# A change to a kernel

A Trainium2 kernel in raw Bass. Each change is traced through the code before it is run; then its result is given, and at the end why.

## The inputs

From the reference program:

~~~python
D_MODEL = 1024
BATCH = 1
SEQ = 512
DEPTH = 1
SB_HEADS = 8
SB_HEAD_DIM = 64
SB_WIDTH = SB_HEADS * SB_HEAD_DIM
SB_BLOCK = 128
GLA_HEADS = 4
GLA_DK = 64
GLA_DV = 128
GLA_KW = GLA_HEADS * GLA_DK
GLA_VW = GLA_HEADS * GLA_DV
GLA_RANK = 16
GLA_TAU = 16.0
GLA_CHUNK = 64
D_FF = 2816
CONV_WIDTH = 3
EPS = 1e-6
IN_SIZES = (SB_WIDTH, SB_WIDTH, SB_WIDTH,
            GLA_KW, GLA_KW, GLA_VW, GLA_VW,
            GLA_RANK,
            D_MODEL, D_MODEL)
IN_TOTAL = sum(IN_SIZES)
DEPTH_2 = 2
N_MIXERS = 2
N_A_LAYERS = (DEPTH_2 + 1) // 2
N_B_LAYERS = DEPTH_2 // 2
CHUNK = 128
GATE_WIDTH = D_MODEL
GATE_GROUPS = 8
GATE_GROUP_DIM = GATE_WIDTH // GATE_GROUPS
WINDOW_DILATIONS = ((128, 1), (512, 4), (2048, 16))
N_DIL_GROUPS = len(WINDOW_DILATIONS)
ATT_HEADS = 8
HEAD_DIM = 64
ATT_WIDTH = ATT_HEADS * HEAD_DIM
N_BUCKETS = 32
MAX_EXACT = N_BUCKETS // 2
REL_MAX_DISTANCE = max(w for w, _ in WINDOW_DILATIONS)
D_FF_2 = 4 * D_MODEL
NEG_INF = -1e30
def setup_inputs(seed=0):
    out = dict(first_inputs(seed))
    for name, value in second_inputs(seed + 1).items():
        if name != "x":
            out[name + "_2"] = value
    return out
def setup_inputs(seed=0):
    import zlib
    import numpy as np
    out = dict(_drawn_inputs(seed))
    spreads = {}
    factors = {'b_gate': 8.0,
     'b_alpha': 2.968,
     'gla_norm_g': 6.777,
     'norm_ffn_g': 3.176,
     'conv_b': 8.0,
     'a_ln_g_2': 2.889,
     'a_ln_b_2': 7.053}
    for name, (base, spread) in spreads.items():
        noise = np.random.default_rng([zlib.crc32(name.encode()), seed]).standard_normal(out[name].shape)
        drawn = base * np.exp(spread * noise) if base else spread * noise
        out[name] = __import__('jax').numpy.asarray(drawn.astype(out[name].dtype))
    for name, factor in factors.items():
        out[name] = (out[name] * factor).astype(out[name].dtype)
    return out
~~~

## The kernel

This version passes the check below. Parts that the changes do not touch are left out, as marked.

~~~python
import math
from contextlib import ExitStack
import numpy as np
import concourse.bass as bass
from concourse import mybir
F32 = mybir.dt.float32
F32R = mybir.dt.float32r
ALU = mybir.AluOpType
ACT = mybir.ActivationFunctionType
AX = mybir.AxisListType.X
P = 128
T = 512
# ... lines 13 to 15 left out
NT = T // P
# ... lines 17 to 19 left out
SLOTS = 4
LOOK = SLOTS - 1
UT = 8
DH = 64
VG = 128
GCH = 64
# ... lines 26 to 65 left out
R0 = {}
# ... lines 67 to 69 left out
    R0[_name] = _n
# ... lines 71 to 84 left out
START_HALVES = slice(0, UT * P // 2), slice(UT * P // 2, UT * P)
# ... lines 86 to 93 left out
CGU_BANKS = (6, 7)
SPATIAL_BEHIND = {3: (0,), 4: (1, 2), 5: (3, 4), 6: (5, 6), 7: (7,)}
CO = {0: 0, 1: 512, 3: 896, 2: 1024}
# ... lines 97 to 103 stand in the diff
LOGITS_AT, TURN_AT, SUMS_AT = {}, {}, {}
V_TURN_AT, V_SPLIT_AT = {}, {}
RESCALE_AT, WEIGHTS_AT = {}, {}
for _p in range(4):
    _d, _l = TICKS * (9 * _p + 6) - 1, TICKS * (9 * _p + 9)
    for _s in range(4):
        _n = 8 * _p + _s
        LOGITS_AT[_d + 3 * _s], TURN_AT[_d + 3 * _s + 2], SUMS_AT[_d + 3 * _s + 5] = _n, _n, _n
        _n += 4
        if _p < 3:
            LOGITS_AT[_l + 5 * _s + 1], TURN_AT[_l + 5 * _s + 3], SUMS_AT[_l + 5 * _s + 5] = _n, _n, _n
        else:
            LOGITS_AT[_l + (-2, -1, 1, 2)[_s]], TURN_AT[_l + (0, 1, 3, 4)[_s]], SUMS_AT[_l + 2 + _s] = _n, _n, _n
    for _o in range(3):
        _k = TICKS * (9 * _p + 3 * (_o + 1))
        V_TURN_AT[_k + (1 if _k < TICKS * DIL_UNITS else 0)] = 3 * _p + _o
        V_SPLIT_AT[_k + (2 if _k < TICKS * DIL_UNITS else 0)] = 3 * _p + _o
    RESCALE_AT[_l + (18 if _p < 3 else 4)] = _p
    WEIGHTS_AT[_l + (19 if _p < 3 else 5)] = _p
PAIRED = STEPS - 4
MULTIPLIED_AT = {}
for _t, _n in LOGITS_AT.items():
    if _n >= PAIRED:
# ... lines 127 to 133 stand in the diff
OUT_LO_AT = {149: 0, 150: 1}
PART_BANKS = {4: 7, 5: 3, 6: 4, 7: 5}
LAST_PARTS = (0, 1, 4, 5, 2, 6, 3, 7)
# ... lines 137 to 141 left out
LAST_TICK = TICKS * DIL_UNITS + KD + 1
HEAD_ROWS = slice(0, 64), slice(64, 128)
def step_of(n):
    return n // 8, n // 4 % 2, n % 4
def at(base, i=None, step=0):
    return base if i is None else i * step + base
class Chain:
    def __init__(self, eng, sem):
        self.eng, self.sem, self.n, self.i, self.step = eng, sem, 0, None, 0
    def __call__(self, ins):
        self.n += 1
        ins.then_inc(self.sem, 1)
        self.eng.wait_ge(self.sem, at(self.n, self.i, self.step))
# ... lines 155 to 161 left out
def build(nc, wst, gaw, xT, prm, cst, wup, wsT, bs, rb, onehot, fdram, out):
    es = ExitStack()
    with es:
        def sb(name, shape, dt=F32, st=es):
            return st.enter_context(nc.sbuf_tensor(name, shape, dt))
        def sem(name):
            return es.enter_context(nc.semaphore(name))
# ... lines 169 to 176 left out
        ident, ones = con[:, 0, :], con[:, 1, :]
# ... lines 178 to 188 left out
        PS = es.enter_context(nc.psum_tensor("ps", [P, 8 * T], F32))
        def bank(b, n=1):
            return PS[:, b * T:(b + n) * T]
# ... lines 192 to 235 left out
        with ExitStack() as m:
# ... lines 237 to 240 left out
            vt = sb("vt", [P, NT, D], F32, m)
            vr = sb("vr", [P, 2, NT, D], F32R, m)
# ... lines 243 to 246 left out
            st6 = sb("st6", [P, NT, 2, 6], F32, m)
            mv = sb("mv", [P, NT, 4], F32, m)
        with ExitStack() as m:
            mh = sb("mh", [P, 2, 16, T], F32R, m)
# ... lines 251 to 266 stand in the diff
            bias_b = sb("bias_b", [P, 4, LOGIT], F32, m)
            dp = sb("dp", [P, 2, 2, 256], F32, m)
            dpt = sb("dpt", [P, 2, 2, 512], F32R, m)
            fsb = dp[0:8, :, :, :].rearrange("p a b c -> p (a b c)")
            with ExitStack() as m2:
                ohs = sb("ohs", [97, 24 + 4 * 256], F32, m2)
            ohr = dpt[0:97, 0, :, :].rearrange("p a c -> p (a c)")
            rbr = dpt[0:97, 1, 0, 0:P]
            oro = sb("oro", [P, 2, T], F32R, m)
            orr = [oro, orm[:, 0, :, :], orm[:, 1, :, :], dqk[:, 1, 0:2, :]]
        def ga_weights(k=None):
            both = whi[:, SLOTS - 1, :].rearrange("p (k c) -> p k c", c=P)
            return both if k is None else both[:, k, :]
# ... lines 280 to 303 left out
        def half_cols(half):
            return slice(half * T // 2, (half + 1) * T // 2)
        def half_bank(half):
            return bank((A0["down11"] + KD - 1 + half) % 2)[:, 0:T // 2]
        def half_tiles(half):
            return range(half * NT // 2, (half + 1) * NT // 2)
        def mixed_halves(g):
            return bank(2 + 2 * (g % 2), 2).rearrange("p (t h c) -> p t h c", h=2, c=P)
        def out_pair(j):
            return orr[j][:, 0, :], orr[j][:, 1, :]
        def step_bank(n):
            return bank(4 + n % 2).rearrange("p (x c) -> p x c", x=2)
        def logit_half(n):
# ... lines 317 to 334 stand in the diff
        s_hi = sem("unit_hi_done")
        s_split = sem("unit_split_done")
        s_unit = sem("unit_multiplied")
# ... lines 338 to 361 left out
        s_r = sem("operand_split_done")
# ... lines 363 to 423 left out
        s_bmm = sem("bias_rows_multiplied")
        s_bdv = sem("bias_rows_copied")
        s_dqk = sem("dilated_qk_split")
# ... lines 427 to 445 stand in the diff
        s_perm = sem("dilated_rows_permuted")
        s_out = sem("out_stored")
        s_fin = sem("out_ready")
# ... lines 449 to 458 left out
        def mm3_heads(pe, heads, first, done=()):
            for i, (a, b) in enumerate(((0, 0), (1, 0), (0, 1))):
                for x, (o, w, v) in enumerate(heads):
                    ins = pe.matmul(o, w[a], v[b], start=first and i == 0, stop=i == 2, skip_group_check=True)
# ... lines 463 to 495 left out
        def _(pe):
# ... lines 497 to 622 left out
            def outputs(p, q):
                if q < 2:
                    pe.wait_ge(s_gdv, 8 * p + 5 + q)
                    for t in range(NT):
                        c = slice(t * P, (t + 1) * P)
                        both = gla_out(q)[:, t, :, :]
                        pe.matmul(both, gtok[:, 2 + 2 * q, c], gatr[:, 2 * q:2 * q + 2, c], start=t % 2 == 0, stop=False,
                                  skip_group_check=True)
                        pe.matmul(both[:, 0, :], gtok[:, 3 + 2 * q, c], gatr[:, 2 * q, c], start=False, stop=True, skip_group_check=True)
                for n in range(1, 8) if q == 3 else ():
                    c = slice(n * GCH, (n + 1) * GCH)
                    half = slice((n % 2) * GCH, (n % 2 + 1) * GCH)
                    for x, r in enumerate(HEAD_ROWS):
                        pe.matmul(gla_out(x)[:, n // 2, :, half], gstr[r, 0, n, :], gqk[r, 0:2, c], start=False, stop=False,
                                  skip_group_check=True)
                    for x, r in enumerate(HEAD_ROWS):
                        ins = pe.matmul(gla_out(x)[:, n // 2, 0, half], gstr[r, 1, n, :], gqk[r, 0, c], start=False, stop=True,
                                        skip_group_check=True)
# ... lines 641 to 675 left out
            def branch(n, count=1):
                if n == 1:
                    pe.wait_ge(s_sbk, 8)
                for j in range(n - 1, n - 1 + count):
                    order = (2, 0, 1, 3) if j == 0 else range(4)
                    def tile(k):
                        if j == 0:
                            pe.wait_ge(s_r, R0["ogla"] + order.index(k) + 1)
# ... lines 684 to 751 left out
            pe.wait_ge(s_r, R0["y"])
# ... lines 753 to 771 left out
            def positions_mixed(g):
                if g == 0:
                    pe.wait_ge(s_r, R0["ug"])
# ... lines 775 to 779 left out
                for t in range(NT):
                    both = mixed_halves(g)[:, t, :, :]
# ... lines 782 to 874 left out
            def logits(n):
                p, part, t = step_of(n)
                if n % 4 == 0:
                    pe.wait_ge(s_dqk, 6 * p + (6 if part else 4))
                if n % 2 == 0 and n or n > PAIRED:
                    pe.wait_ge(s_dad, n)
                rows = [slice(0, 64), slice(64, 128)]
                if part:
                    c = slice(T - (t + 1) * P, T - t * P)
                    k0 = (t - 1) * P if t else 0
                    blocks = [(2, c, slice(k0, (t + 1) * P), slice(0 if t else P, 2 * P))]
                else:
                    blocks = [(o, slice((3 - t) * P, (4 - t) * P), slice(t * P, (t + 1) * P), slice(o * P, (o + 1) * P)) for o in range(2)]
                for i, (o, q, k, c) in enumerate(blocks):
                    for a, b in ((0, 2), (1, 2), (0, 3)):
                        for x, r in enumerate(rows):
                            ins = pe.matmul(logit_half(n)[:, x, c], dqk[r, o, a, q], dqk[r, o, b, k],
                                            start=n % 2 == 0 and i == 0 and (a, b) == (0, 2), stop=b == 3, skip_group_check=True)
                ins.then_inc(s_dlo, 1)
            def turned(n):
                pe.wait_ge(s_dac, n + 1)
                if n >= 2:
                    pe.wait_ge(s_dsp, n - 1)
                for x in range(2):
                    for j in range(first_col(n) // P, 2):
                        c = slice(j * P, (j + 1) * P)
                        ins = pe.transpose(step_bank(n)[:, x, c], dp[:, n % 2, x, c], ident)
                ins.then_inc(s_dtr, 1)
            def sums(n):
                p, part, t = step_of(n)
                pe.wait_ge(s_dsp, n + 1)
# ... lines 906 to 930 stand in the diff
                ins.then_inc(s_dtv, 1)
            def out_part(m):
                if m == 0:
                    pe.wait_ge(s_r, R0["dilo"] + 3)
                if m < 4:
                    acc_wait(A0["dilout"] + m)
                if m == 4:
                    pe.wait_ge(s_dvs, 12)
                if m == 5:
                    pe.wait_ge(s_dad, STEPS)
                if m == 6:
                    pe.wait_ge(s_dsp, STEPS)
                for k in range(3):
# ... lines 944 to 946 left out
                    ins = mm3(pe, part_bank(m), w_tile(u % SLOTS, f), out_pair(k), k == 0, k == 2 and m < 4)
                    if f == UT - 1:
# ... lines 949 to 958 stand in the diff
                if tick in TURN_AT:
                    turned(TURN_AT[tick])
# ... lines 961 to 977 stand in the diff
                dense(U0["dil"] + k, A0["dil"] + k, full(1), xs, tick=lambda q: attend(TICKS * k + q), **own)
                if k == 0:
                    norm("down01")
            for tick in range(TICKS * 36, LAST_TICK):
                attend(tick)
            pe.wait_ge(s_r, R0["up10"])
            u = U0["dilout"] + 3
            unit_ready(u)
            for m in LAST_PARTS:
                if m < 4:
                    acc_wait(A0["dilout"] + 4 + m)
                ins = mm3(pe, part_bank(m), w_tile(u % SLOTS, m), out_pair(3), m < 4, True)
# ... lines 990 to 1016 left out
        def _(act):
            chain = Chain(act, s_ach)
            def hi(u, i=None, s=0):
# ... lines 1020 to 1025 left out
                act.activation(whi[:, n % SLOTS, :], raw[:, n % 2, :], ACT.Copy).then_inc(s_hi, 1)
# ... lines 1027 to 1036 left out
            def rms(name):
                act.wait_ge(s_nmm, N0[name] + 1)
                act.activation(rtmp[:, :], bank(7), ACT.Sqrt, bias=eps[:, 0:1], scale=1.0 / D).then_inc(s_nsq, 1)
# ... lines 1040 to 1054 left out
            for what, m in START_ORDER:
                if what == "ga":
                    act.wait_ge(s_gld, 16)
                    act.wait_ge(s_gaz, 1)
                    act.activation(ga_weights()[:, :, 0:GA], gaf[:, :, :], ACT.Copy).then_inc(s_gah, 1)
                elif what == "x":
# ... lines 1061 to 1063 left out
                    act.activation(xhi[:, m, :], h[:, m, :], ACT.Copy, scale=par[:, 8 * G_MIX + m:8 * G_MIX + m + 1]).then_inc(s_xhi, 1)
                else:
                    c = START_HALVES[what == "second"]
                    act.wait_ge(s_raw[m] if what == "second" else s_fld[m], 16)
                    act.activation(whi[:, m, c], raw[:, m, c], ACT.Copy).then_inc(s_hi if what == "second" else s_fhi, 1)
# ... lines 1069 to 1077 left out
            for what, p in GLA_PLAN:
# ... lines 1079 to 1081 left out
                elif what == "decay":
# ... lines 1083 to 1088 left out
                    act.activation(gt[:, 1, :], gt[:, 1, :], ACT.Ln, bias=1.0).then_inc(s_gad, 1)
                elif (what, p) == ("turn", 0):
# ... lines 1091 to 1094 left out
                    act.activation(gar[4 * GA:6 * GA, :], ga[:, :], ACT.Copy).then_inc(s_gah, 1)
                elif what == "cumulate":
# ... lines 1097 to 1101 left out
                    act.activation(gt[:, 6, :], gt[:, 3, :], ACT.Exp, scale=1 / TAU).then_inc(s_gad, 1)
                elif what == "norms":
                    for x in range(2):
# ... lines 1105 to 1107 left out
                        act.activation(grm[:, x, :], bank(5 + x), ACT.Sqrt, bias=eps[:, 0:1], scale=1.0 / VG).then_inc(s_gac, 1)
                if before == "outputs":
                    for x in range(2):
                        act.wait_ge(s_gpe, 11 * p_before + 8 + x)
                        act.activation(o_gla[:, 2 * p_before + x, :].rearrange("p (t c) -> p t c", c=P), gla_out(x)[:, :, 0, :],
                                       ACT.Copy).then_inc(s_goc, 1)
# ... lines 1114 to 1116 left out
            def outputs_swapped(p):
# ... lines 1118 to 1121 left out
                act.activation(swapped[DH:P, :], products_bank(p, 1)[0:DH, :], ACT.Copy).then_inc(s_swp, 1)
            def weights_hi(p, x):
                act.wait_ge(s_spe, 6 * p + 4 + x)
                act.activation(weights_pair(x)[0], turned_bank(p, x)[:, 0:CW], ACT.Copy).then_inc(s_swh, 1)
# ... lines 1126 to 1150 left out
            for j in range(KD):
# ... lines 1152 to 1155 left out
                for m in range(2):
                    f = 2 * j + m
                    g, b = (gate(KD + f), 1) if j < 4 else (gate(f - KD), 0)
                    act.activation(g, g, ACT.Sigmoid,
                                   bias=par[:, 8 * (G_BG + b) + f % KD:8 * (G_BG + b) + f % KD + 1]).then_inc(s_sig, 1)
# ... lines 1161 to 1164 left out
            act.activation(par[:, 8 * G_C1:8 * G_C1 + KD], par[:, 8 * G_C1:8 * G_C1 + KD], ACT.Sqrt, bias=eps[:, 0:1]).then_inc(s_gnc, 1)
# ... lines 1166 to 1172 left out
            with act.Fori(0, 2, 1) as i:
                for m in range(4):
# ... lines 1175 to 1180 left out
                    act.activation(xhi[:, k, :], h[:, k, :], ACT.Copy, scale=gain(G_X1)).then_inc(s_xhi, 1)
# ... lines 1182 to 1188 left out
            for n, e in enumerate((eps2, eps)):
                act.activation(rtk[:, NT * n:NT * n + NT], bank(7)[:, NT * n:NT * n + NT], ACT.Sqrt, bias=e[:, 0:1], scale=1.0 / D).then_inc(s_ctr, 1)
# ... lines 1191 to 1200 left out
            def v_hi(t):
                act.wait_ge(s_lnd, t + 1)
                act.activation(vr[:, 0, t, :], vt[:, t, :], ACT.Copy).then_inc(s_vhi, 1)
# ... lines 1204 to 1208 left out
            act.activation(mv[:, :, 2], mv[:, :, 1], ACT.Sqrt, bias=eps[:, 0:1]).then_inc(s_lns, 1)
# ... lines 1210 to 1214 left out
            def gated_hi(g):
                act.wait_ge(s_grw, g + 1)
                act.activation(ugh[:, g, :], rtm[:, g % 2, :], ACT.Copy).then_inc(s_uhi, 1)
# ... lines 1218 to 1231 left out
            def mlp(layer, g):
                for half in range(2):
# ... lines 1234 to 1258 left out
                    else:
# ... lines 1260 to 1268 left out
                        def last_rms(half):
                            t = half_tiles(half)
                            act.wait_ge(s_nmm, N0["down11"] + 1 + half)
                            act.activation(rtok[:, t[0]:t[-1] + 1], bank(7)[:, t[0]:t[-1] + 1], ACT.Sqrt, bias=eps[:, 0:1],
# ... lines 1273 to 1280 left out
            def factors(p):
                act.wait_ge(s_min, p + 1)
                for k in (1, 2):
                    ins = act.activation(cAB[:, k, :, p, :], cAB[:, k, :, p, :], ACT.Exp)
                ins.then_inc(s_mex, 1)
            def attend(tick):
                if tick in OUT_HI_AT:
                    hi(U0["dilout"] + OUT_HI_AT[tick])
# ... lines 1289 to 1295 stand in the diff
                    act.wait_ge(s_dtr, n + 1)
                    if n >= 2:
                        act.wait_ge(s_dpv, n - 1)
                    hi3 = dpt[:, n % 2, 0, :].rearrange("p (x c) -> p x c", x=2)
# ... lines 1300 to 1314 stand in the diff
            for k in range(36):
                hi(U0["dil"] + k)
                for q in range(TICKS):
                    attend(TICKS * k + q)
            for tick in range(TICKS * 36, LAST_TICK):
# ... lines 1320 to 1330 left out
        def _(dve):
# ... lines 1332 to 1351 left out
            def split(hi_, lo_, src, sem_=None):
                chain(dve.tensor_copy(hi_, src))
                ins = dve.tensor_tensor(lo_, src, hi_.bitcast(F32), ALU.subtract)
                if sem_ is None:
                    chain(ins)
                else:
                    ins.then_inc(sem_, 1)
            def residual(name, turns, nu, ng, g, own=None):
                u, a = U0[name], A0[name]
                step = nu // ng
                def group(m, b, i=None):
# ... lines 1363 to 1366 left out
                    dve.tensor_tensor(hm, hm, bank(b), ALU.add).then_inc(s_free, 1)
# ... lines 1368 to 1375 left out
            def rows(u, a, dst, i=None, us=0, b=None):
                dve.wait_ge(s_unit, at(u + 1, i, us))
                dve.tensor_tensor(dst, bank(a % 2 if b is None else b), rbc[:, :], ALU.mult).then_inc(s_free, 1)
            dve.memset(sq[:, :, :], 0.0).then_inc(s_wz, 1)
            dve.wait_ge(s_par, 16)
            def first_sum(m):
                dve.wait_ge(s_sqd, m + 1)
                if m == 1:
                    dve.tensor_tensor(ssum[:, :], sq8[:, 0, :], sq8[:, 1, :], ALU.add).then_inc(s_ss, 2)
                else:
                    dve.wait_ge(s_ss, m)
                    dve.tensor_tensor(ssum[:, :], ssum[:, :], sq8[:, m, :], ALU.add).then_inc(s_ss, 1)
# ... lines 1388 to 1412 left out
            dve.tensor_tensor(ga[:, :], bank(GA_BANK)[0:2 * GA, :], rbc[0:2 * GA, :], ALU.mult).then_inc(s_free, 1)
            def normed(f):
# ... lines 1415 to 1417 left out
                dve.scalar_tensor_tensor(o, o, par[:, C_GG + f:C_GG + f + 1], grm[:, f % 2, :], ALU.mult, ALU.mult).then_inc(s_gdn, 1)
# ... lines 1419 to 1427 left out
            for what, p in DVE_GLA_PLAN:
# ... lines 1429 to 1439 left out
                elif what == "cumulate":
# ... lines 1441 to 1447 left out
                    dve.tensor_tensor_scan(cum, smask[:, :], gt[:, 0, :], 0.0, ALU.mult, ALU.add).then_inc(s_gdc, 1)
                    dve.wait_ge(s_gdc, 3 * p + 1)
                    c3 = cum.rearrange("p (n c) -> p n c", c=GCH)
                    lastc = c3[:, :, GCH - 1:GCH].to_broadcast([P, 8, GCH])
                    dve.tensor_tensor(gt[:, 3, :].rearrange("p (n c) -> p n c", c=GCH), lastc, c3, ALU.subtract).then_inc(s_gdc, 1)
                elif what == "scale":
# ... lines 1454 to 1459 left out
                    dve.tensor_tensor(gt[:, 7, :], gf[:, 1, :], gt[:, 6, :], ALU.mult).then_inc(s_gdc, 1)
# ... lines 1461 to 1492 left out
            def qk(u, a, p, which=(0, 1), ahead=True):
                for j in which:
# ... lines 1495 to 1500 left out
                    dve.scalar_tensor_tensor(dst, bank((a + j) % 2), DH ** -0.5 if j == 0 else 1.0, rbc[:, :], ALU.mult,
                                             ALU.mult).then_inc(s_free, 1)
# ... lines 1503 to 1520 left out
            for p in range(4):
# ... lines 1522 to 1534 left out
                def broken(x):
# ... lines 1536 to 1540 left out
                    dve.tensor_tensor(b[:, 0:CW - 1], b[:, 0:CW - 1], k[:, 1:CW], ALU.mult).then_inc(s_swt, 1)
# ... lines 1542 to 1580 left out
            for j in range(KD):
# ... lines 1582 to 1591 left out
                for m in range(2):
# ... lines 1593 to 1595 left out
                    dve.tensor_tensor(g, g, bank(BRANCH_BANKS[a % 4]), ALU.mult).then_inc(s_free, 1)
# ... lines 1597 to 1607 left out
            dve.tensor_tensor(par[:, 8 * G_C1:8 * G_C1 + KD], g_fin, g_fin, ALU.mult).then_inc(s_gns, 1)
# ... lines 1609 to 1612 left out
            def hidden_tile(m, i=None):
# ... lines 1614 to 1623 left out
                dve.scalar_tensor_tensor(t, apad[:, 0:T], tap(0), t, ALU.mult, ALU.add).then_inc(s_cv, 1)
# ... lines 1625 to 1648 left out
            def statistics(f, t):
                dve.wait_ge(s_cac, NT * f + t + 1)
                chain(dve.bn_stats(st6[:, t, f, :], vt[:, t, f * T:(f + 1) * T]))
            def first_block_normed(m):
                dve.scalar_tensor_tensor(h[:, m, :], h[:, m, :], par[:, 8 * G_FIN + m:8 * G_FIN + m + 1], bank(6),
                                         ALU.mult, ALU.mult).then_inc(s_h2, 1)
# ... lines 1655 to 1675 left out
            def layer_norm(t):
                v = vt[:, t, :]
                dve.tensor_scalar(v, v, mv[:, t, 0:1], mv[:, t, 3:4], ALU.subtract, ALU.mult).then_inc(s_lnd, 1)
            def v_lo(t):
                dve.wait_ge(s_vhi, t + 1)
                dve.tensor_tensor(vr[:, 1, t, :], vt[:, t, :], vr[:, 0, t, :].bitcast(F32), ALU.subtract).then_inc(s_r, 1)
# ... lines 1682 to 1684 left out
            def gated(g):
                dve.wait_ge(s_spa, g + 1)
                dve.wait_ge(s_bs2, 1)
                if g >= 2:
                    dve.wait_ge(s_r, R0["ug"] + g - 1)
# ... lines 1690 to 1694 left out
                dve.scalar_tensor_tensor(m4, halves[:, :, 0, :], gain, m4, ALU.mult, ALU.add).then_inc(s_sgv, 1)
                dve.wait_ge(s_sgv, g + 1)
                dve.wait_ge(s_gu, g + 1)
                dve.tensor_tensor(rtm[:, g % 2, :], uf[:, g, :], rtm[:, g % 2, :], ALU.mult).then_inc(s_grw, 1)
            def gated_lo(g):
                dve.wait_ge(s_uhi, g + 1)
                dve.tensor_tensor(ugl[:, g, :], rtm[:, g % 2, :], ugh[:, g, :].bitcast(F32), ALU.subtract).then_inc(s_r, 1)
# ... lines 1702 to 1724 left out
            def mlp(layer, g):
                for half in range(2):
                    up, dn = f"up{layer}{half}", f"down{layer}{half}"
                    k0 = 32 * layer + 16 * half
                    def up_out(m, acc, i=None):
                        dve.wait_ge(s_unit, at(U0[up] + m + 1, i, 4))
                        dve.scalar_tensor_tensor(mr[:, m % 2, :], acc, 0.0, rbc[:, :], ALU.max, ALU.mult).then_inc(s_free, 1)
# ... lines 1732 to 1775 left out
                    else:
                        for m in range(KD - 1):
# ... lines 1778 to 1781 left out
                            dve.tensor_tensor(hm, hm, bank((A0[dn] + m) % 2), ALU.add).then_inc(s_free, 1)
# ... lines 1783 to 1790 left out
            def out_of_bank(k):
# ... lines 1792 to 1803 left out
                dve.scalar_tensor_tensor(back, acc, DH ** -0.5 if j == 0 else 1.0, r, ALU.mult,
                                         ALU.mult).then_inc(s_free, 1)
                dve.wait_ge(s_free, a + 1)
                if p and j == 0:
                    dve.wait_ge(s_dlo, 8 * p - (4 if o < 2 else 0))
                split(dqk[:, o, 2 * j, :], dqk[:, o, 2 * j + 1, :], dst, s_dqk)
# ... lines 1810 to 1835 stand in the diff
                elif m != LAST_PARTS[-1]:
                    dve.wait_ge(s_dop, 4 + LAST_PARTS.index(m) + 1)
                else:
                    dve.wait_ge(s_unit, U0["dilout"] + 4)
# ... lines 1840 to 1850 stand in the diff
                dve.wait_ge(s_dhi, n + 1)
                dve.tensor_tensor(lo3[:, :, c0:], step_bank(n)[:, :, c0:], hi3[:, :, c0:].bitcast(F32),
# ... lines 1853 to 1859 stand in the diff
                dve.wait_ge(s_dlo, bank_logits_done(n))
                if n >= 2:
                    dve.wait_ge(s_dac, n - 1)
# ... lines 1863 to 1869 stand in the diff
                if PART_AT.get(tick - 1, 4) < 4:
# ... lines 1871 to 1878 stand in the diff
                    probs_lo(TURN_AT[tick])
                if tick in V_SPLIT_AT:
                    v = V_SPLIT_AT[tick]
# ... lines 1882 to 1890 stand in the diff
                    weights(WEIGHTS_AT[tick])
            dve.wait_ge(s_bld, 128)
            for tick in range(LAST_TICK):
                k, q = tick // TICKS, tick % TICKS
# ... lines 1895 to 1897 left out
                if q == 1 and k < 36:
                    lo(U0["dil"] + k)
                attend(tick)
# ... lines 1901 to 1907 stand in the diff
                if m < KD - 1:
                    add_part(m + 1, 1)
                x_lo(m, X0["dilout"] + m, G_MLP2 + 1)
# ... lines 1911 to 1917 left out
            def last_add(half):
                hm = h[:, KD - 1, half_cols(half)]
                dve.wait_ge(s_half, half + 1)
                dve.tensor_tensor(hm, hm, half_bank(half), ALU.add).then_inc(s_free, 1)
# ... lines 1922 to 1925 left out
            def last_normed(half, tiles):
                c = half_cols(half)
                dve.wait_ge(s_rbb, half + 1)
                for m in tiles:
                    dve.scalar_tensor_tensor(h[:, m, c], h[:, m, c], par[:, 8 * G_FIN2 + m:8 * G_FIN2 + m + 1], bank(6)[:, c],
                                             ALU.mult, ALU.mult).then_inc(s_fin, 1)
# ... lines 1932 to 1939 left out
        def _(pool):
# ... lines 1941 to 1968 left out
            for p in range(4):
                for x in range(2):
                    pool.wait_ge(s_sbk, 2 * p + x + 1)
                    for j in range(NT):
                        d = stick_and_keep(x, slice(ZO[j] + P * j, ZO[j] + P * j + P))
# ... lines 1974 to 1976 left out
            for f in range(KD):
                pool.wait_ge(s_free, A0["branch"] + KD + f + 1)
                if f >= 2:
                    pool.wait_ge(s_r, R0["y"] + f - 1)
                pool.tensor_tensor(yf[:, f % 2, :], gate(f), gate(KD + f), ALU.add).then_inc(s_yad, 1)
            sum_squares("wout")
            for m in range(KD):
                for n, dst in ((2 * m, ssum), (2 * m + 1, ssum2)):
# ... lines 1985 to 1987 left out
                    else:
                        pool.wait_ge(s_ss, S0["ffout"] + n - 1)
                        ins = pool.tensor_tensor(dst[:, :], dst[:, :], sq[:, n % 2, :], ALU.add)
                    ins.then_inc(s_ss, 1)
            pool.wait_ge(s_cld, 32)
            pool.affine_select(out=wsf[:, :, :], in_=wsf[:, :, :], pattern=[[0, KD], [1, P]], compare_op=ALU.is_ge, fill=0.0,
# ... lines 1994 to 2010 stand in the diff
    n, exact = 32, 16
    nf = np.maximum(distance, 1).astype(np.float32)
# ... lines 2013 to 2101 left out
~~~

## The check

Each version is built for the chip and then run in the instruction-level simulator with its race detector on. The run must end, and the outputs must be finite and agree with the reference within bounds. A version can fail by a data race, a semaphore race, a deadlock, NaN or inf, wrong values, a read of memory that it has not written, or a refusal by the build. The simulator fills memory that was never written with NaN and refuses most reads of bytes that still belong to an earlier tile.

## Change 1, to the kernel above

~~~diff
--- before.py
+++ after.py
@@ -97,7 +97,7 @@
 ZO = {3: 0, 2: 512, 0: 896, 1: 1024}
 CW = 1280
 LOGIT = 512
-DEN, NMAX, ROW = 2 * DH, 2 * DH + 2, 2 * DH + 4
+DEN, NMAX, STATS = 0, 2, 4
 TICKS = 4
 STEPS = 32
 DIL_UNITS = 36
@@ -127,7 +127,12 @@
         MULTIPLIED_AT[_t] = (_n,)
     elif _n % 2 == 0:
         MULTIPLIED_AT[_t - 1] = (_n, _n + 1)
-OUT_TURN_AT = {64: 0, 100: 1, 137: 2}
+FACTOR_ROWS_AT = {}
+FACTORS_ON_AT = {}
+for _p in range(3):
+    for _part in range(2):
+        FACTOR_ROWS_AT[TICKS * 9 * (_p + 1) + 21 + _part] = _p, _part
+        FACTORS_ON_AT[TICKS * 9 * (_p + 1) + 22 + _part] = _p, _part
 OUT_SPLIT_AT = {65: 0, 101: 1, 138: 2}
 PART_AT = {TICKS * DIL_UNITS + _m: _m for _m in range(8)}
 OUT_HI_AT = {148: 0, 150: 1, 151: 2}
@@ -251,16 +256,22 @@
             mr = sb("mr", [P, 2, T], F32, m)
             ms = sb("ms", [P, 2, T], F32, m)
         with ExitStack() as m:
-            oA = sb("oA", [P, NT, 4, ROW], F32, m)
-            oB = sb("oB", [P, NT, 4, ROW], F32, m)
-            oP = sb("oP", [P, NT, 4, ROW], F32, m)
+            oA = sb("oA", [P, T], F32, m)
+            oB = sb("oB", [P, T], F32, m)
+            oM = sb("oM", [P, T], F32, m)
+            sA = sb("sA", [P, NT, 4, STATS], F32, m)
+            sB = sb("sB", [P, NT, 4, STATS], F32, m)
+            sP = sb("sP", [P, NT, 4, STATS], F32, m)
+            cross = sb("cross", [P, P], F32, m)
+            factored = sb("factored", [P, 2, NT, 2 * DH], F32, m)
+            lows = sb("lows", [P, 2, P], F32, m)
             dqk = sb("dqk", [P, 3, 4, T], F32R, m)
-            dvt = sb("dvt", [P, 3, 2, T], F32R, m)
+            dvt = sb("dvt", [P, 3, NT, 4, DH], F32R, m)
             mtmp = sb("mtmp", [P, 2, T], F32, m)
             dvf = sb("dvf", [P, T], F32, m)
             dl = sb("dl", [P, 2, 2, 256], F32, m)
             cAB = sb("cAB", [P, 4, NT, 4, 2], F32, m)
-            sb("behind_mlp", [P, 36 * T - 3 * NT * 4 * ROW - 23 * T - NT * 32], F32, m)
+            sb("behind_mlp", [P, 36 * T - 28 * T - 3 * NT * 4 * STATS - 3 * P - NT * 32], F32, m)
             with ExitStack() as m2:
                 bias_a = sb("bias_a", [P, 4, LOGIT], F32, m2)
             orm = sb("orm", [P, 2, 2, T], F32R, m)
@@ -317,18 +328,18 @@
             return bank(2, 2).rearrange("p (x h c) -> p x h c", x=2, h=2)[:, :, n % 2, :]
         def bank_logits_done(n):
             return n + 1 if n >= PAIRED else n - n % 2 + 2
-        def sum_halves():
-            both = bank(6)[:, 0:2 * P].rearrange("p (x h d) -> p x h d", x=2, h=2)
-            return both[:, :, 0, :], both[:, :, 1, :]
-        def step_out(n):
+        def sum_parts(x, half):
+            return bank(6).rearrange("p (x h c) -> p x h c", x=2, h=2)[:, x, half, :]
+        def step_cols(n):
             p, part, t = step_of(n)
-            o = oA[:, t, p, 0:DEN] if part else oB[:, 3 - t, p, 0:DEN]
-            return o.rearrange("p (x d) -> p x d", x=2)
+            return (oA if part else oB)[:, (3 - t) * P:(4 - t) * P]
+        def stats_of(n):
+            p, part, t = step_of(n)
+            return sA[:, t, p, :] if part else sB[:, 3 - t, p, :]
+        def factor_bank(p, part):
+            return bank(6) if part else bank(7 if p < 3 else 2)
         def first_col(n):
             return P if step_of(n)[1:] == (1, 0) else 0
-        def weigh(eng, p, parts):
-            return [eng.tensor_tensor(o, o, cAB[:, k, :, p, :].unsqueeze(3).to_broadcast([P, NT, 2, DH]), ALU.mult)
-                    for k, o in ((k, tile[:, :, p, 0:DEN].rearrange("p t (x d) -> p t x d", d=DH)) for k, tile in parts)]
         def hl(tile, k):
             return tile[:, 0, k, :], tile[:, 1, k, :]
         s_raw = [sem("raw0_loaded"), sem("raw1_loaded")]
@@ -427,19 +438,21 @@
         s_dtv = sem("dilated_v_transposed")
         s_dvs = sem("dilated_v_split")
         s_dlo = sem("dilated_logits_multiplied")
-        s_dof = sem("dilated_outputs_copied")
+        s_dof = sem("dilated_outputs_complete")
+        s_dsm = sem("dilated_high_sums_added")
+        s_dcl = sem("dilated_low_sums_copied")
         s_min = sem("dilated_maxima_compared")
         s_mex = sem("merge_factors_done")
         s_fac = sem("first_merge_factors_ready")
         s_pmr = sem("first_pairs_merged")
-        s_mrg = sem("dilated_merged")
         s_dop = sem("dilated_projection_part")
-        s_otr = sem("dilated_outputs_transposed")
+        s_frw = sem("merge_factor_rows_spread")
+        s_fml = sem("merge_factors_multiplied")
         s_dtr = sem("dilated_transposed")
         s_dpv = sem("dilated_values_multiplied")
         s_dad = sem("dilated_bias_added")
         s_dlg = sem("dilated_logits_done")
-        s_dco = sem("dilated_outputs_half_copied")
+        s_dco = sem("dilated_cross_sums_copied")
         s_dac = sem("dilated_exp_done")
         s_dhi = sem("dilated_probs_hi_done")
         s_dsp = sem("dilated_probs_split")
@@ -906,25 +919,24 @@
                 if n % 4 == 0:
                     pe.wait_ge(s_dvs, 3 * p + (3 if part else 2))
                 if n:
-                    pe.wait_ge(s_dof, n)
-                start = True
+                    pe.wait_ge(s_dsm, n)
+                    pe.wait_ge(s_dcl, n)
+                if n % 8 == 0 and n:
+                    pe.wait_ge(s_fml, 2 * p)
                 for x in range(2):
                     for j in range(first_col(n) // P, 2):
                         o, kt = (2, t - 1 + j) if part else (j, t)
-                        v = slice(kt * P + 64 * x, kt * P + 64 * x + 64)
                         c = slice(x * 256 + j * P, x * 256 + (j + 1) * P)
-                        both = bank(6)[:, x * P:(x + 1) * P].rearrange("p (h d) -> p h d", h=2)
-                        pe.matmul(both, dpt[:, n % 2, 0, c], dvt[:, o, :, v], start=start, stop=False, skip_group_check=True)
-                        ins = pe.matmul(both[:, 0, :], dpt[:, n % 2, 1, c], dvt[:, o, 0, v], start=False, stop=True,
-                                        skip_group_check=True)
-                        start = False
+                        both = bank(6)[:, x * 256:(x + 1) * 256].rearrange("p (h c) -> p h c", h=2)
+                        ins = pe.matmul(both, dvt[:, o, kt, 2 * x:2 * x + 2, :].rearrange("p b d -> p (b d)"), dpt[:, n % 2, :, c],
+                                        start=x == 0 and j == first_col(n) // P, stop=j == 1, skip_group_check=True)
                 ins.then_inc(s_dpv, 1)
             def v_turned(v):
                 pe.wait_ge(s_free, A0["dil"] + 3 * (v + 1))
                 if v:
                     pe.wait_ge(s_dvs, v)
-                if v in (5, 8, 11):
-                    pe.wait_ge(s_r, R0["dilo"] + v // 3)
+                if v in (4, 7, 10):
+                    pe.wait_ge(s_fml, 2 * (v // 3) - 1)
                 for t in range(NT):
                     src = dvf[:, t * P:(t + 1) * P] if v % 3 == 2 else dvf[:, t::4]
                     ins = pe.transpose(bank(7)[:, t * P:(t + 1) * P], src, ident)
@@ -949,10 +961,18 @@
                         ins.then_inc(s_unit, 1)
                 if m < 4:
                     ins.then_inc(s_dop, 1)
-            def outputs_turned(j, b):
+            def factor_rows(p, part):
+                pe.wait_ge(s_fac, 2 * p + part + 1)
+                if part:
+                    pe.wait_ge(s_dsm, 8 * p + 8)
+                    pe.wait_ge(s_dcl, 8 * p + 8)
+                elif p < 3:
+                    pe.wait_ge(s_dvs, 3 * p + 4)
+                else:
+                    pe.wait_ge(s_dad, STEPS)
                 for t in range(NT):
-                    ins = pe.transpose(bank(b)[:, t * P:(t + 1) * P], oA[:, t, j, 0:DEN], ident)
-                ins.then_inc(s_otr, 1)
+                    ins = pe.transpose(factor_bank(p, part)[:, (3 - t) * P:(4 - t) * P], factored[:, part, t, :], ident)
+                ins.then_inc(s_frw, 1)
             def attend(tick):
                 if tick in SUMS_AT:
                     sums(SUMS_AT[tick])
@@ -961,17 +981,14 @@
                 for n in MULTIPLIED_AT.get(tick, ()):
                     logits(n)
                 if tick == TICKS * DIL_UNITS + 7:
-                    pe.wait_ge(s_mrg, 1)
-                    outputs_turned(3, 2)
+                    factor_rows(3, 0)
+                    factor_rows(3, 1)
                 if tick in PART_AT:
                     out_part(PART_AT[tick])
                 if tick in V_TURN_AT:
                     v_turned(V_TURN_AT[tick])
-                if tick in OUT_TURN_AT:
-                    j = OUT_TURN_AT[tick]
-                    pe.wait_ge(s_pmr, j + 1)
-                    pe.wait_ge(s_dvs, 3 * j + 5)
-                    outputs_turned(j, 7)
+                if tick in FACTOR_ROWS_AT:
+                    factor_rows(*FACTOR_ROWS_AT[tick])
             for k in range(36):
                 xs = x_tile if k else fresh(x_tile, s_x, X0["down01"])
                 own = dict(banks=(DIL_BANK,) * 2, free=True) if k == 2 else {}
@@ -1289,7 +1306,12 @@
                 if tick in SUMS_AT:
                     n = SUMS_AT[tick]
                     act.wait_ge(s_dpv, n + 1)
-                    act.activation(step_out(n), sum_halves()[0], ACT.Copy).then_inc(s_dco, 1)
+                    act.activation(cross[0:DH, :], sum_parts(0, 0)[DH:P, :], ACT.Copy)
+                    act.activation(cross[DH:P, :], sum_parts(1, 0)[0:DH, :], ACT.Copy).then_inc(s_dco, 1)
+                    if n >= 2:
+                        act.wait_ge(s_dof, n - 1)
+                    act.activation(lows[0:DH, n % 2, :], sum_parts(0, 1)[0:DH, :], ACT.Copy)
+                    act.activation(lows[DH:P, n % 2, :], sum_parts(1, 1)[DH:P, :], ACT.Copy).then_inc(s_dcl, 1)
                 if tick in TURN_AT:
                     n = TURN_AT[tick]
                     c0 = first_col(n)
@@ -1300,15 +1322,14 @@
                     act.activation(hi3[:, :, c0:], step_bank(n)[:, :, c0:], ACT.Copy).then_inc(s_dhi, 1)
                 if tick in LOGITS_AT:
                     n = LOGITS_AT[tick]
-                    p, part, t = step_of(n)
-                    o, tt = (oA, t) if part else (oB, 3 - t)
+                    stats = stats_of(n)
                     c0 = first_col(n)
                     act.wait_ge(s_dlg, n + 1)
                     if n >= 2:
                         act.wait_ge(s_dtr, n - 1)
                     for x in range(2):
-                        ins = act.activation(dp[:, n % 2, x, c0:], dl[:, n % 2, x, c0:], ACT.Exp, bias=o[:, tt, p, NMAX + x:NMAX + x + 1],
-                                             accum_out=o[:, tt, p, DEN + x:DEN + x + 1])
+                        ins = act.activation(dp[:, n % 2, x, c0:], dl[:, n % 2, x, c0:], ACT.Exp, bias=stats[:, NMAX + x:NMAX + x + 1],
+                                             accum_out=stats[:, DEN + x:DEN + x + 1])
                     ins.then_inc(s_dac, 1)
                 if tick in RESCALE_AT:
                     factors(RESCALE_AT[tick])
@@ -1810,26 +1831,32 @@
             def rescale(p):
                 dve.wait_ge(s_perm, 64 * (p + 1))
                 dve.wait_ge(s_dlg, 8 * p + 8)
-                nA, nB = oA[:, :, p, NMAX:ROW], oP[:, :, p, NMAX:ROW]
+                nA, nB = sA[:, :, p, NMAX:STATS], sP[:, :, p, NMAX:STATS]
                 chain(dve.tensor_tensor(cAB[:, 0, :, p, :], nA, nB, ALU.min))
                 chain(dve.tensor_tensor(cAB[:, 1, :, p, :], cAB[:, 0, :, p, :], nA, ALU.subtract))
                 dve.tensor_tensor(cAB[:, 2, :, p, :], cAB[:, 0, :, p, :], nB, ALU.subtract).then_inc(s_min, 1)
             def weights(p):
                 c1, c2, c3 = (cAB[:, k, :, p, :] for k in (1, 2, 3))
-                dA, dB = oA[:, :, p, DEN:NMAX], oP[:, :, p, DEN:NMAX]
+                dA, dB = sA[:, :, p, DEN:NMAX], sP[:, :, p, DEN:NMAX]
                 dve.wait_ge(s_mex, p + 1)
                 dve.wait_ge(s_dac, 8 * p + 8)
                 chain(dve.tensor_tensor(dA, dA, c1, ALU.mult))
                 chain(dve.tensor_tensor(dB, dB, c2, ALU.mult))
                 chain(dve.tensor_tensor(dA, dA, dB, ALU.add))
                 chain(dve.reciprocal(c3, dA))
-                chain(dve.tensor_tensor(c1, c1, c3, ALU.mult))
-                dve.tensor_tensor(c2, c2, c3, ALU.mult).then_inc(s_fac, 1)
-                if p == 3:
-                    dve.wait_ge(s_fac, 4)
-                    dve.wait_ge(s_dof, STEPS)
-                    chain(weigh(dve, 3, [(1, oA), (2, oP)])[1])
-                    dve.tensor_tensor(oA[:, :, 3, 0:DEN], oA[:, :, 3, 0:DEN], oP[:, :, 3, 0:DEN], ALU.add).then_inc(s_mrg, 1)
+                if p:
+                    dve.wait_ge(s_frw, 2 * p)
+                for part, c in enumerate((c2, c1)):
+                    c, r = (v.unsqueeze(3).to_broadcast([P, NT, 2, DH]) for v in (c, c3))
+                    dve.tensor_tensor(factored[:, part, :, :].rearrange("p t (x d) -> p t x d", d=DH), c, r, ALU.mult).then_inc(s_fac, 1)
+            def factors_on(p, part):
+                dve.wait_ge(s_frw, 2 * p + part + 1)
+                dve.wait_ge(s_dof, 8 * p + 4 * part + 4)
+                if part:
+                    dve.tensor_tensor(oA[:, :], oA[:, :], factor_bank(p, part), ALU.mult).then_inc(s_fml, 1)
+                else:
+                    m3, f3 = (v.rearrange("p (i s) -> p i s", s=4) for v in (oM[:, :], factor_bank(p, part)))
+                    dve.tensor_tensor(m3, oB[:, :].rearrange("p (s i) -> p i s", s=4), f3, ALU.mult).then_inc(s_fml, 1)
             def add_part(m, part):
                 if part == 0:
                     dve.wait_ge(s_dop, m + 1)
@@ -1840,11 +1867,13 @@
                 if part and m == 0:
                     dve.wait_ge(s_free, A0["dilout"] + 4)
                 dve.tensor_tensor(h[:, m, :], h[:, m, :], part_bank(m), ALU.add).then_inc(s_free, 1)
-            def outputs_split(j, b):
-                dve.wait_ge(s_otr, j + 1)
-                b3 = bank(b).rearrange("p (t q) -> p t q", q=P)[:, :, ::-1]
-                o_hi, o_lo = (o.rearrange("p (t q) -> p t q", q=P) for o in out_pair(j))
-                split(o_hi, o_lo, b3, s_r)
+            def outputs_split(j):
+                if j < 3:
+                    dve.wait_ge(s_pmr, j + 1)
+                else:
+                    dve.wait_ge(s_fml, 8)
+                    chain(dve.tensor_tensor(oM[:, :], oM[:, :], oA[:, :], ALU.add))
+                split(*out_pair(j), oM[:, ::-1], s_r)
             def probs_lo(n):
                 c0 = first_col(n)
                 hi3, lo3 = (dpt[:, n % 2, part, :].rearrange("p (x c) -> p x c", x=2) for part in range(2))
@@ -1853,7 +1882,6 @@
                                   ALU.subtract).then_inc(s_dsp, 1)
             def logits_masked(n):
                 p, part, t = step_of(n)
-                o, tt = (oA, t) if part else (oB, 3 - t)
                 c0 = first_col(n)
                 b0 = 0 if part else 256
                 z = logit_half(n)
@@ -1863,7 +1891,7 @@
                 dve.tensor_tensor(dl[:, n % 2, :, c0:], z[:, :, c0:256], bias_of(p)[:, :, b0 + c0:b0 + 256],
                                   ALU.add).then_inc(s_dad, 1)
                 dve.wait_ge(s_dad, n + 1)
-                dve.tensor_reduce(o[:, tt, p, NMAX:ROW], dl[:, n % 2, :, c0:], AX, ALU.max, negate=True).then_inc(s_dlg, 1)
+                dve.tensor_reduce(stats_of(n)[:, NMAX:STATS], dl[:, n % 2, :, c0:], AX, ALU.max, negate=True).then_inc(s_dlg, 1)
             def attend(tick):
                 if tick in OUT_LO_AT:
                     lo(U0["dilout"] + OUT_LO_AT[tick])
@@ -1871,8 +1899,10 @@
                     add_part(PART_AT[tick - 1], 0)
                 if tick in SUMS_AT:
                     n = SUMS_AT[tick]
+                    o = step_cols(n)
                     dve.wait_ge(s_dco, n + 1)
-                    dve.tensor_tensor(step_out(n), sum_halves()[1], step_out(n), ALU.add).then_inc(s_dof, 1)
+                    dve.tensor_tensor(o[0:DH, :], sum_parts(0, 0)[0:DH, :], cross[0:DH, :], ALU.add)
+                    dve.tensor_tensor(o[DH:P, :], sum_parts(1, 0)[DH:P, :], cross[DH:P, :], ALU.add).then_inc(s_dsm, 1)
                 if tick in LOGITS_AT:
                     logits_masked(LOGITS_AT[tick])
                 if tick in TURN_AT:
@@ -1882,9 +1912,11 @@
                     dve.wait_ge(s_dtv, v + 1)
                     if v >= 3:
                         dve.wait_ge(s_dpv, 8 * (v // 3) - (4 if v % 3 < 2 else 0))
-                    split(dvt[:, v % 3, 0, :], dvt[:, v % 3, 1, :], bank(7), s_dvs)
+                    split(dvt[:, v % 3, :, 0::3, :], dvt[:, v % 3, :, 1:3, :], bank(7).rearrange("p (t x d) -> p t x d", x=2, d=DH), s_dvs)
+                if tick in FACTORS_ON_AT:
+                    factors_on(*FACTORS_ON_AT[tick])
                 if tick in OUT_SPLIT_AT:
-                    outputs_split(OUT_SPLIT_AT[tick], 7)
+                    outputs_split(OUT_SPLIT_AT[tick])
                 if tick in RESCALE_AT:
                     rescale(RESCALE_AT[tick])
                 if tick in WEIGHTS_AT:
@@ -1901,7 +1933,9 @@
                 if late and k <= 36:
                     out_of_bank(k - 1)
                 if tick == 150:
-                    outputs_split(3, 2)
+                    factors_on(3, 0)
+                    factors_on(3, 1)
+                    outputs_split(3)
             lo(U0["dilout"] + 2)
             add_part(0, 1)
             for m in range(KD):
@@ -1994,17 +2028,19 @@
                                base=0, channel_multiplier=-1).then_inc(s_cpo, 1)
             sum_squares("cgout")
             sum_squares("down01")
-            for p in range(4):
-                pool.wait_ge(s_dof, 8 * p + 4)
-                for t in range(NT):
-                    pool.dma_start(oP[:, t, p:p + 1, :], oB[96 - 32 * t:P - 32 * t, :, p:p + 1, :]).then_inc(s_perm, 16)
-                if p == 3:
-                    break
-                pool.wait_ge(s_fac, p + 1)
-                pool.wait_ge(s_dof, 8 * p + 8)
-                chain(weigh(pool, p, [(1, oA), (2, oP)])[1])
-                o = oA[:, :, p, 0:DEN]
-                pool.tensor_tensor(o, o, oP[:, :, p, 0:DEN], ALU.add).then_inc(s_pmr, 1)
+            for n in range(STEPS):
+                p, part, t = step_of(n)
+                o = step_cols(n)
+                pool.wait_ge(s_dsm, n + 1)
+                pool.wait_ge(s_dcl, n + 1)
+                pool.tensor_tensor(o, o, lows[:, n % 2, :], ALU.add).then_inc(s_dof, 1)
+                if n % 8 == 3:
+                    pool.wait_ge(s_dac, n + 1)
+                    for t in range(NT):
+                        pool.dma_start(sP[:, t, p:p + 1, :], sB[96 - 32 * t:P - 32 * t, :, p:p + 1, :]).then_inc(s_perm, 16)
+                if n % 8 == 7 and p < 3:
+                    pool.wait_ge(s_fml, 2 * p + 2)
+                    pool.tensor_tensor(oM[:, :], oM[:, :], oA[:, :], ALU.add).then_inc(s_pmr, 1)
             sum_squares("dilout")
             sum_squares("down11", KD - 1)
 def bucket(distance):
~~~

### Trace

1. Hunks in order.
- Constants: `DEN, NMAX, STATS = 0, 2, 4`; `OUT_TURN_AT` gives way to `FACTOR_ROWS_AT` and `FACTORS_ON_AT`.
- SBUF: `oA`, `oB`, `oM` become [P, T]; `sA`, `sB`, `sP`, `cross`, `factored`, `lows` are new; `dvt` is reshaped; the `behind_mlp` filler is recomputed.
- Helpers: `sum_parts` (all of bank 6), `step_cols`, `stats_of`, `factor_bank` (banks 6, 7, 2).
- Semaphores: `s_dsm`, `s_dcl`, `s_frw`, `s_fml` arrive; `s_mrg`, `s_otr` go.
- PE: `sums` has V stationary; `factor_rows` replaces `outputs_turned`; waits change in `v_turned`.
- ACT: four copies per step. DVE: two adds per step, factors, `factors_on`, `outputs_split`. Pool: a low add per step, statistics DMAs and the merge.

2. Does the filler keep the total? In units of T: oA, oB, oM 3; factored 1024/512 = 2; dqk 12; dvt 3·4·4·64 = 3072, so 6; mtmp 2; dvf 1; dl 2. That is 28T. The statistics take 3·NT·4·4 = 192, cross plus lows take 3P, and cAB takes 128 = NT·32. All agree with the subtraction, so later addresses do not move. The first writes here follow dilated projection units, which PE issues after the first MLP's products.

3. Are V blocks and operands matched? `0::3` puts the high parts in blocks 0 and 3; `1:3` puts the low parts in 1 and 2. For x=0 the stationary 128 columns are high then low, so output partitions 0–63 are high. For x=1 they are low then high. Half 0 uses high probabilities, half 1 low ones. `sum_parts(0, 0)[0:DH]` is high·high, `[DH:P]` is the cross term, and `sum_parts(0, 1)[0:DH]` is the remaining term. For x=1, `[0:DH]` is cross and `[DH:P]` is high. The copies and adds select exactly these.

4. Does the start flag damage an accumulation? x=0 and x=1 fill columns 0–255 and 256–511 of bank 6. The flag `start=x == 0 and j == first_col(n) // P` is set once. The Trainium skill's PSUM page says it clears the bits of the whole bank over the written quadrants. The x=1 products then overwrite first and add at the second j. For n=0, `first_col` is 0 and the start falls on j=0. For n=4, part 1 with t=0, it is P, only j=1 runs and j=1 starts. Closed.

5. Layout by number. Token tile t, row i stands at column (3−t)·128+i in `oA`. The old permutation took row i from partition 96−32t+i//4 of tile i%4. With r and s for these, 4r+s = (3−t)·128+i. `oM` is viewed as `(i s)` and `oB` as `(s i)`, which is this map. `factor_rows` writes tile t at (3−t)·P. The reversal `oM[:, ::-1]` sends the column to t·128+127−i, the old `::-1` inside each tile. `enumerate((c2, c1))` gives B to part 0 and A to part 1. Values agree.

6. Statistics. Part 0 of pair p writes all four columns of `sB` through `accum_out` and the max reduce. Pool waits `s_dac` at n+1 for n = 3, 11, 19, 27, and ACT had waited `s_dlg` before each exp. Four DMAs give `s_perm` 64 per pair, and `rescale` waits 64(p+1), the full count. `sP` is therefore written before its read.

7. Do the waits close without a cycle? For p=0: sums(7) at tick 56, weights at 55, rows (0,0) at 57, rows (0,1) at 58, factors at 58 and 59, output split at 65. Rows (0,0) need `s_fac` 1 and `s_dvs` 4; V split 3 is at tick 50. Rows (0,1) need `s_dsm` and `s_dcl` at 8. `factors_on(0, 1)` needs `s_dof` 8, which Pool increments before waiting `s_fml` 2. sums(8) at tick 64 needs `s_fml` 2. V turn 4 at tick 61 needs `s_fml` 1, protecting bank 7. A middle trip, p=2: rows at 129 and 130, V turn 9 at 121, V turn 10 at 133; the same order. Last, p=3: SUMS end at 149, weights at 149, PE rows at 151, while DVE at 150 waits `s_frw` 7 and 8. PE needs nothing issued by DVE after that point before these rows: `s_fac`, `s_dsm` come from tick 149. No Pool `s_fml` wait exists for p=3. No cycle appears. How `out_part` obtains its weight units lies in omitted lines and is not altered.

8. Reuse of buffers. `cross`: ACT rewrites it after `s_dpv` n+1, and PE had waited `s_dsm` n, so DVE's read is done. `lows`: two slots; ACT waits `s_dof` n−1, which covers Pool's read of n−2. `factored`: DVE waits `s_frw` 2p. `oM`: Pool's merge is followed by `s_pmr`, waited in `outputs_split` before `factors_on(p+1, 0)` writes on the same engine. `oA`: next written at n=12, tick 77, after DVE's wait on `s_pmr` at 65. `oB`: read at 58 by DVE, next written by DVE at 64. The first unsignalled copy and add of each pair are followed by a signalled one on the same FIFO engine.

9. Legality. Each DVE operation has at most one PSUM input; Pool's new adds touch only `oA`, `oB`, `oM`, `lows`, all SBUF. ACT moves 64 partitions from base 64 to base 0, as `outputs_swapped` does between other halves. Two-input SBUF operations start in one quadrant.

10. Bank 6 between ACT and DVE. `s_dco` is incremented after the second cross copy. DVE then reads `sum_parts(0, 0)[0:DH, :]`, while ACT reads `sum_parts(0, 1)[0:DH, :]` for `lows`. At n=0 no `s_dof` wait separates them. Both touch bank 6, quadrants 0 and 1, and nothing orders them. The PSUM page says two engines reading one bank and quadrant together also collide on silicon. The columns differ and neither writes, so no value can change by ordering alone. Whether the simulator's detector counts two reads is not shown by the printed lines. This stays open.

11. The writer side is closed: PE rewrites bank 6 only after `s_dsm` and `s_dcl` for n, and after `s_fml` at pair boundaries. Bank 2 for p=3 waits `s_dad` 32.

12. Weighing: values, space, waits and reuse all close. The one remaining fault is the unordered pair of reads in step 10, which would fail as a bank conflict if reads count. As it is no read/write pair, the forecast leans to a pass with that doubt. The riskiest new access is PE's rewrite of bank 6, closed by `pe.wait_ge(s_dcl, n)` beside `pe.wait_ge(s_dsm, n)`.

Verdict before the run: it passes the check (chance of passing: 60 in 100).

### Result

The version failed with a data race.

~~~text
PsumBankConflict: PSUM bank conflict (core 0): DVE READ(ps) and the earlier Activation READ(ps) both use PSUM bank 6, partitions 0-31, and nothing orders them: the earlier instruction is Activation instruction #502 and engine DVE is only synchronized with Activation instructions through #501.
Prior Instruction I-9915 : ACT Activation out=[dt.float32@lows_set:[[256, 64], [1, 128]]] in=[dt.float32@ps_set+3200:[[4096, 64], [1, 128]], 0, 1, 0] func=ActivationFunctionType.Copy 
Current Instruction I-12820 : DVE TensorTensor wait:S[dilated_cross_sums_copied]>=1 out=[dt.float32@oB_set+384:[[512, 64], [1, 128]]] in=[dt.float32@ps_set+3072:[[4096, 64], [1, 128]], dt.float32@cross_set:[[128, 64], [1, 128]]] op=AluOpType.add 
~~~

## Trying a fix

Step 10 of the trace found this fault. Activation #502 is the first `lows` copy; DVE waited only for `dilated_cross_sums_copied` (`s_dco`), which reaches #501, the second cross copy. The bank rule counts two reads. DVE's adds must follow both low copies, which `s_dcl` signals.

~~~diff
--- before.py
+++ after.py
@@ -1901,5 +1901,5 @@
                     n = SUMS_AT[tick]
                     o = step_cols(n)
-                    dve.wait_ge(s_dco, n + 1)
+                    dve.wait_ge(s_dcl, n + 1)
                     dve.tensor_tensor(o[0:DH, :], sum_parts(0, 0)[0:DH, :], cross[0:DH, :], ALU.add)
                     dve.tensor_tensor(o[DH:P, :], sum_parts(1, 0)[DH:P, :], cross[DH:P, :], ALU.add).then_inc(s_dsm, 1)
~~~

`s_dcl` at n+1 follows all four ACT copies of step n, so it orders both adds after every ACT read of bank 6 and still covers `cross`. No cycle comes in: ACT's `s_dof` wait at n−1 needs only the adds of step n−2, and Pool's `s_fml` wait sits between pairs, before step 8p+8. `s_dco` stays counted but unwaited. The risk left is a second fault in the new factor or layout path, which the first one hid. Chance of passing: 82 in 100.

The patched version passed the check.

The run confirms that both adds now follow the `lows` copies; the patched version was not run on a chip. It cures the fault with one wait. It gives up the overlap of the first add with the second `lows` copy, which use different quadrants, and from n=2 the adds also wait, through ACT's `s_dof` wait, for Pool's add of step n−2. The increment of `s_dco` now serves no wait.

## Why change 1 failed

The deciding rule, in the message and on the Trainium skill's PSUM page, is that two engines may not use one bank and quadrant at once, reads included, whatever the columns.

Before the change ACT made one bank-6 copy per step, the one carrying `s_dco`, so DVE read afterwards. On a chip, overlapping reads raise `PSUM_COLLISION` and mostly return wrong data.

The trace in hindsight. Step 10 found the exact pair and then misjudged it: "neither writes, so no value can change by ordering alone". The PSUM page contradicts this. It names ScalarE-read with VectorE-read, covers disjoint columns, and reports that colliding readers mostly get wrong data. The step took the checker's view as the open question, and step 12 leaned to a pass because it was "no read/write pair".

The gap is not limited to n=0: for n≥2 the wait `act.wait_ge(s_dof, n - 1)` concerns an earlier step and orders nothing against this step's DVE adds. Step 8's closing of the unsignalled copies by queue order is not what failed, and the patched version still relies on it: one increment of `s_dcl` stands for all four copies. The layout, the waits at pair boundaries and the space sum of steps 2, 5 and 7 hold.

To carry over. When a change splits a PSUM evacuation between ScalarE and VectorE, check that any two accesses by the two engines to one bank and quadrant are ordered, one way or the other, and not merely that a read follows the copy whose data it needs; disjoint columns and the absence of a write do not excuse it.
